# A change to a kernel

A Trainium2 kernel in Tile. Each change is traced through the code before it is run; then its result is given, and at the end why.

## The inputs

From the reference program:

~~~python
D_MODEL = 1024
BATCH = 1
SEQ = 1024
DEPTH = 1
CHUNK = 64
LEFT_CHUNKS = 8
BAND = (LEFT_CHUNKS + 1) * CHUNK
Q_BLOCK = 128
MLA_HEADS = 8
MLA_Q_RANK = 256
MLA_KV_RANK = 128
MLA_NOPE = 64
MLA_ROPE = 32
MLA_QK = MLA_NOPE + MLA_ROPE
MLA_V = 64
ROPE_THETA = 10000.0
CA_HEADS = 8
CA_HEAD_DIM = 64
REL_CLIP = 128
D_MIX = MLA_HEADS * MLA_V + CA_HEADS * CA_HEAD_DIM
D_IN = MLA_Q_RANK + MLA_KV_RANK + MLA_ROPE + 3 * CA_HEADS * CA_HEAD_DIM
D_FF = 2816
CONV_WIDTH = 3
N_MOD = 6
EPS = 1e-6
NEG_INF = -1e30
kernel_name = "hybrid_mla_chunkband_convffn_adaln"
_drawn_inputs = setup_inputs
def setup_inputs(seed: int = 0) -> dict:
    key = jax.random.key(seed)
    ks = jax.random.split(key, 24)
    f32 = jnp.float32
    def nrm(k, shape, fan_in):
        return jax.random.normal(k, shape, f32) * (fan_in ** -0.5)
    def gain(k, shape):
        return 1.0 + 0.05 * jax.random.normal(k, shape, f32)
    L = DEPTH
    x = jax.random.normal(ks[0], (BATCH, SEQ, D_MODEL), f32)
    c = jax.random.normal(ks[1], (BATCH, D_MODEL), f32)
    offsets = jax.random.randint(ks[2], (BATCH, 1), 0, 4096, dtype=jnp.int32)
    positions = (offsets + jnp.arange(SEQ, dtype=jnp.int32)[None, :]).astype(jnp.int32)
    return {
        "x": x,
        "c": c,
        "positions": positions,
        "w_ada": nrm(ks[3], (L, D_MODEL, N_MOD * D_MODEL), D_MODEL),
        "b_ada": 0.02 * jax.random.normal(ks[4], (L, N_MOD * D_MODEL), f32),
        "g_attn_norm": gain(ks[5], (L, D_MODEL)),
        "w_in": nrm(ks[6], (L, D_MODEL, D_IN), D_MODEL),
        "g_q_latent": gain(ks[7], (L, MLA_Q_RANK)),
        "g_kv_latent": gain(ks[8], (L, MLA_KV_RANK)),
        "w_q_up": nrm(ks[9], (L, MLA_Q_RANK, MLA_HEADS * MLA_QK), MLA_Q_RANK),
        "w_kv_up": nrm(ks[10], (L, MLA_KV_RANK, MLA_HEADS * (MLA_NOPE + MLA_V)), MLA_KV_RANK),
        "g_mla_q": gain(ks[11], (L, MLA_QK)),
        "g_mla_k": gain(ks[12], (L, MLA_QK)),
        "g_ca_q": gain(ks[13], (L, CA_HEAD_DIM)),
        "g_ca_k": gain(ks[14], (L, CA_HEAD_DIM)),
        "rel_bias": 0.5 * jax.random.normal(ks[15], (L, CA_HEADS, 2 * REL_CLIP + 1), f32),
        "w_out": nrm(ks[16], (L, D_MIX, D_MODEL), D_MIX),
        "g_mlp_norm": gain(ks[17], (L, D_MODEL)),
        "w_up": nrm(ks[18], (L, D_MODEL, 2 * D_FF), D_MODEL),
        "conv_w": nrm(ks[19], (L, CONV_WIDTH, 2 * D_FF), CONV_WIDTH),
        "conv_b": 0.02 * jax.random.normal(ks[20], (L, 2 * D_FF), f32),
        "w_down": nrm(ks[21], (L, D_FF, D_MODEL), D_FF),
    }
def setup_inputs(seed=0):
    import zlib
    import numpy as np
    out = dict(_drawn_inputs(seed))
    spreads = {}
    factors = {'g_attn_norm': 8.0,
     'g_q_latent': 8.0,
     'g_kv_latent': 5.771,
     'g_mla_q': 8.0,
     'g_mla_k': 8.0,
     'g_ca_q': 8.0,
     'g_ca_k': 8.0,
     'conv_b': 18.254,
     'g_mlp_norm': 6.295}
    for name, (base, spread) in spreads.items():
        noise = np.random.default_rng([zlib.crc32(name.encode()), seed]).standard_normal(out[name].shape)
        drawn = base * np.exp(spread * noise) if base else spread * noise
        out[name] = __import__('jax').numpy.asarray(drawn.astype(out[name].dtype))
    for name, factor in factors.items():
        out[name] = (out[name] * factor).astype(out[name].dtype)
    return out
~~~

## The kernel

This version passes the check below. Parts that the changes do not touch are left out, as marked.

~~~python
import math
from contextlib import ExitStack
import numpy as np
import concourse.bacc as bacc
import concourse.bass as bass
import concourse.tile as tile
from concourse import mybir
from concourse.bass_utils import run_bass_kernel_spmd
from concourse.masks import make_identity
F32 = mybir.dt.float32
F32R = mybir.dt.float32r
F16 = mybir.dt.float16
# ... lines 13 to 16 left out
AX = mybir.AxisListType
PSUM = bass.MemoryType.PSUM
MUL, ADD, SUB, MIN, MAX = ALU.mult, ALU.add, ALU.subtract, ALU.min, ALU.max
P = 128
D = 1024
S = 1024
NT = S // P
ND = D // P
# ... lines 25 to 27 left out
BIG = 1e30
QR, KVR, ROPE, NOPE, VD = 256, 128, 32, 64, 64
QK = NOPE + ROPE
HD = 64
# ... lines 32 to 44 stand in the diff
C_RB = 159
C_CV = 167
NC_PACK = C_CV + 44 * 4
TWO_PI = 2.0 * math.pi
# ... lines 49 to 51 left out
def layer_kernel(ctx, tc, I, out):
    nc = tc.nc
    pe, act, dve, pool, sp = nc.tensor, nc.scalar, nc.vector, nc.gpsimd, nc.sync
    def f32(ap):
        return ap.bitcast(F32)
    def scale_pool(o, i, s):
        pool.tensor_scalar(o, i, s, 1.0, op0=MUL, op1=MUL)
    def hi_of(eng, o, i):
        if eng == "a":
            act.activation(o, i, AF.Copy)
        elif eng == "p":
            pool.tensor_scalar(o, i, 1.0, 0.0, op0=MUL, op1=ADD)
        else:
            dve.tensor_copy(o, i)
    def lo_of(eng, o, i, hi):
        (pool if eng == "p" else dve).tensor_tensor(o, i, f32(hi), op=SUB)
    cst = ctx.enter_context(tc.tile_pool(name="cst", bufs=1))
    dram = ctx.enter_context(tc.tile_pool(name="dram", bufs=1, space=bass.MemoryType.DRAM))
    oT_d = dram.tile([ND, P, S], F32, name="oT_d")
    part_d = dram.tile([NT, P, D], F32, name="part_d")
    ga_d = dram.tile([P, D], F32, name="ga_d")
    x1_d = dram.tile([NT, P, D], F32, name="x1_d")
    g_d = dram.tile([NF, P, S], F32, name="g_d")
    pk = cst.tile([P, NC_PACK], F32, name="pk")
    sp.dma_start(pk[:], I["pack"])
    pos_i = cst.tile([P, NT], I32, name="pos_i")
    sp.dma_start(pos_i[:], I["pos"])
    ident = cst.tile([P, P], F32, name="ident")
    make_identity(nc, ident)
    ones = cst.tile([P, P], F32, name="ones")
# ... lines 82 to 87 stand in the diff
    gk_ca = cst.tile([P, 1], F32, name="gk_ca")
    dve.scalar_tensor_tensor(gk_ca[:], pk[:, C_CAQ:C_CAQ + 1], -(HD ** -0.5),
                             pk[:, C_CAK:C_CAK + 1], op0=MUL, op1=MUL)
    gk_m = cst.tile([P, 1], F32, name="gk_m")
    dve.scalar_tensor_tensor(gk_m[:QK], pk[:QK, C_MQ:C_MQ + 1], -(QK ** -0.5),
                             pk[:QK, C_MK:C_MK + 1], op0=MUL, op1=MUL)
    dve.memset(gk_m[NOPE:QK], -(QK ** -0.5))
    def rsqrt_mean(r, ss, n, cols=None):
        sc = ss if cols is None else ss[:, cols]
        pool.tensor_scalar(sc, sc, 1.0 / n, EPS, op0=MUL, op1=ADD)
        pool.tensor_tensor(r, ss, nhalf[:].to_broadcast(list(r.shape)), op=ALU.pow)
    right = tc.tile_pool(name="hw", bufs=1, side="right")
    hw = right.__enter__()
    att_pg = tc.tile_pool(name="apg", bufs=1, side="left")
    apg = att_pg.__enter__()
# ... lines 103 to 106 left out
    psA = tc.tile_pool(name="psA", bufs=1, space=PSUM)
    ps = psA.__enter__()
    startp = tc.tile_pool(name="start", bufs=1, side="left")
    st = startp.__enter__()
    def rtile(name, shape=(P, 512), dt=F32):
        return apg.tile(list(shape), dt, name=name, tag="R", bufs=4)
    def qtile(name):
        return apg.tile([P, 512], F32, name=name, tag="sq", bufs=2)
    def atile(name):
        return apg.tile([P, 256], F32, name=name, tag="A", bufs=3)
    def pgtile(shape, dt, name):
        return apg.tile(shape, dt, name=name, tag="pg", bufs=6)
    def gemm3(pt, pairs, start=True, stop=True):
        n = len(pairs)
        for i, (sh, sl, mh, ml) in enumerate(pairs):
            pe.matmul(pt, sh, mh, start=(start and i == 0), stop=False)
            pe.matmul(pt, sh, ml, start=False, stop=False)
            pe.matmul(pt, sl, mh, start=False, stop=(stop and i == n - 1))
    trail = []
    def gemm3_f(pt, pairs, step=GSTEP):
# ... lines 127 to 135 left out
    def load_w(name, src, ncol, he="a", ssw=None):
        tiles = []
        for k in range(ND):
            if ncol <= 256:
                w = hw.tile([P, 2, 256], F32R, name=f"{name}s{k}", tag="ws", bufs=16)
                hi, lo = w[:, 0, :ncol], w[:, 1, :ncol]
            else:
                wh = hw.tile([P, 512], F32R, name=f"{name}h{k}", tag="ws", bufs=16)
                wl = hw.tile([P, 512], F32R, name=f"{name}l{k}", tag="ws", bufs=16)
                hi, lo = wh[:, :ncol], wl[:, :ncol]
# ... lines 146 to 170 left out
    csb = st.tile([P, D], F32, name="csb")
    sp.dma_start(csb[:], I["c_rep"])
    act.activation(csb[:], csb[:], AF.Silu)
    bsc = st.tile([P, ND], F32, name="bsc")
    dve.tensor_scalar(bsc[:], pk[:, C_B + 8:C_B + 16], 1.0, None, op0=ADD)
    load_ada(0)
    for t in range(NT):
        xt = xs[t]
        junk = st.tile([P, D], mybir.dt.bfloat16, name=f"xj{t}", tag="hv", bufs=2)
        act.activation(junk[:], xt[:], AF.Square, accum_out=ssx[:, t:t + 1])
# ... lines 181 to 187 stand in the diff
            return buf[cnt[0] // 4 % 6][:, cnt[0] % 4]
        def rnd(src, q):
            o = T()
            dve.tensor_scalar(o, src, q, MAGIC, op0=MUL, op1=ADD)
            dve.tensor_scalar(o, o, MAGIC, None, op0=SUB)
            return o
        def fma(n, c, b):
            o = T()
            dve.scalar_tensor_tensor(o, n, c, b, op0=MUL, op1=ADD)
            return o
        p1 = _grid(TWO_PI, 2.0 ** -9)
# ... lines 199 to 212 left out
        nm = rnd(rem, 2.0 ** -8)
        lo = fma(nm, -(2.0 ** 8), rem)
        tot = reduce(lo)
        for n, w in ((nh, 2.0 ** 20), (nm, 2.0 ** 8)):
            c = w - round(w / TWO_PI) * TWO_PI
            c1 = _grid(c, 2.0 ** -9)
# ... lines 219 to 232 left out
        for tab, c0 in ((tabq, C_RQ), (tabk, C_RK)):
# ... lines 234 to 240 left out
    def mod_transpose(src, k, h, row, pspool, psum_tag, pb, hpool, tag, tmp, nbuf, heng, leng):
        pt = pspool.tile([P, 512], F32, name=f"ht_ps{row}_{k}_{h}", tag=psum_tag, bufs=pb)
        for j in range(4):
            pe.transpose(pt[:, j * P:(j + 1) * P], src(j), ident[:])
        pg = hpool.tile([P, 2, 512], F32R, name=f"hT{row}_{k}_{h}", tag=tag, bufs=nbuf)
        a, b = modT[:, row, k:k + 1], modT[:, row + 1, k:k + 1]
        v = tmp.tile([P, 512], F32, name=f"hv{row}_{k}_{h}", tag="hv", bufs=2)
        if heng == "a":
            act.activation(pg[:, 0], pt[:], AF.Identity, scale=a, bias=b)
        act.activation(v[:], pt[:], AF.Identity, scale=a, bias=b)
        if heng != "a":
            hi_of(heng, pg[:, 0], v[:])
        lo_of(leng, pg[:, 1], v[:], pg[:, 0])
# ... lines 254 to 260 stand in the diff
        tmp = cst.tile([P, 1], F32, name=f"adat{d}", tag="adat", bufs=2)
        for i, (init, o) in enumerate(((bsc[:, d:d + 1], tmp[:]), (pk[:, C_B + d:C_B + d + 1], modT[:, 1, d:d + 1]))):
            w = wada[2 * d + i]
            dve.tensor_tensor_reduce(w[:], w[:], csb[:], 1.0, init, MUL, ADD, accum_out=o)
        dve.tensor_tensor(modT[:, 0, d:d + 1], tmp[:], pk[:, C_GA + d:C_GA + d + 1], op=MUL)
        for h in range(2):
            hT[d, h] = mod_transpose(lambda j: xs[4 * h + j][:, d * P:(d + 1) * P], d, h, 0, ps, ("T", "pv")[h], 1,
                                     hw, "hT", st, 16, "ap"[h], "pv"[h])
# ... lines 269 to 277 stand in the diff
    def pow2_scale(nm, ssw, b2, n, fac):
        t = cst.tile([P, 3, ND], F32, name=f"vs{nm}")
        dve.tensor_tensor(t[:, 0, :n], ssw, b2, op=MUL)
        pt = ps.tile([P, 512], F32, name=f"vsp{nm}", tag="mm", bufs=2)
        pe.matmul(pt[:, :n], ones[:], t[:, 0, :n], start=True, stop=True)
        dve.tensor_reduce(t[:, 1, 0:1], pt[:, :n], axis=AX.X, op=ADD)
        dve.tensor_scalar(t[:, 1, 0:1], t[:, 1, 0:1], fac, 1e-30, op0=MUL, op1=ADD)
        pool.tensor_tensor(t[:, 1, 1:2], t[:, 1, 0:1], nhalf[:], op=ALU.pow)
        ab = cst.tile([P, 2], F32, name=f"vab{nm}")
        dve.tensor_scalar(t[:, 2, 0:1].bitcast(I32), t[:, 1, 1:2].bitcast(I32), 0x7F800000, None, op0=ALU.bitwise_and)
        dve.reciprocal(t[:, 2, 1:2], t[:, 2, 0:1])
# ... lines 289 to 295 stand in the diff
    hb2 = cst.tile([P, ND], F32, name="hb2")
    dve.tensor_tensor(hb2[:], modT[:, 0, :], modT[:, 0, :], op=MUL)
    dve.scalar_tensor_tensor(hb[:], hb[:], 1.0 / D, hb2[:], op0=MUL, op1=ADD)
    gb2 = cst.tile([P, 1], F32, name="gb2")
    dve.tensor_tensor(gb2[:], pk[:, C_GKL:C_GKL + 1], pk[:, C_GKL:C_GKL + 1], op=MUL)
    def qk_norm(src_psum, nm, qn, j0):
        raw = rtile(f"raw{nm}")
        act.activation(raw[:], src_psum, AF.Copy)
        sq = qtile(f"sq{nm}")
        act.activation(sq[:], raw[:], AF.Square)
        ss = cst.tile([P, 8], F32, name=f"ss{nm}", tag="ss", bufs=4)
        r = cst.tile([P, 8], F32, name=f"r{nm}", tag="rr", bufs=4)
        dve.tensor_reduce(ss[:], sq[:].rearrange("p (a b) -> p a b", a=8), axis=AX.X, op=ADD)
        rsqrt_mean(r[:], ss[:], HD)
        pool.tensor_tensor(qn[:, j0:j0 + 2, :].rearrange("p t (a b) -> p (t a) b", a=4),
                           raw[:].rearrange("p (a b) -> p a b", a=8),
                           r[:].unsqueeze(2).to_broadcast([P, 8, HD]), op=MUL)
    def proj2(pt, t0, w, ncol):
        for i in range(2):
            h, j = divmod(t0 + i, 4)
            sl = slice(j * P, (j + 1) * P)
            yield from gemm3_f(pt[:, i * ncol:(i + 1) * ncol],
                               [(hT[k, h][:, 0, sl], hT[k, h][:, 1, sl]) + w[k] for k in range(ND)])
    qns, vts = {}, {}
    def f_qk(p):
        w = load_w(f"wq{p}_", I["w_qk"][p], 256)
        for h in range(2):
            qns[p, h] = pgtile([P, 4, 256], F32, f"qn{p}_{h}")
        for t in range(0, NT, 2):
# ... lines 325 to 330 stand in the diff
        for t in range(0, NT, 2):
# ... lines 332 to 352 stand in the diff
                acc = atile(f"aacc{m}_{n}")
                c0 = m * D + n * 256
                for k in range(ND):
                    w = atile(f"aw{m}_{n}_{k}")
                    sp.dma_start(w[:], I["w_ada"][k * P:(k + 1) * P, c0:c0 + 256])
                    if k == 0:
                        dve.tensor_scalar(acc[:], w[:], cs[:, 0:1], None, op0=MUL)
                    else:
                        dve.scalar_tensor_tensor(acc[:], w[:], cs[:, k:k + 1], acc[:], op0=MUL, op1=ADD)
# ... lines 362 to 365 left out
                pt = ps.tile([P, 512], F32, name=f"p_ada{m}_{n}", tag="mm", bufs=2)
# ... lines 367 to 380 left out
    def gate_bcast(pt, acc, c0, w, alloc):
        br = alloc(f"brow{c0}")
# ... lines 383 to 395 left out
    def f_m():
        w = load_w("wm_", I["w_m"], NM)
        lat = {}
        for t in range(NT):
            h, j = divmod(t, 4)
            sl = slice(j * P, (j + 1) * P)
            pt = ps.tile([P, 512], F32, name=f"mp_{t}", tag="mm", bufs=2)
# ... lines 403 to 407 left out
            r = cst.tile([P, 2], F32, name=f"mr_{t}", tag="rr", bufs=4)
            act.activation(sq[:, :QR], raw[:, :QR], AF.Square, accum_out=ss[:, 0:1])
            act.activation(sq[:, QR:QR + KVR], raw[:, QR:QR + KVR], AF.Square, accum_out=ss[:, 1:2])
            act.activation(sq[:, QR + KVR:NM], raw[:, QR + KVR:NM], AF.Square, accum_out=ssr[:, t:t + 1])
            pool.tensor_scalar(ss[:, 0:1], ss[:, 0:1], 1.0 / QR, EPS, op0=MUL, op1=ADD)
            rsqrt_mean(r[:], ss[:], KVR, cols=slice(1, 2))
            pool.tensor_scalar(raw[:, :QR], raw[:, :QR], r[:, 0:1], 1.0, op0=MUL, op1=MUL)
            pool.tensor_scalar(raw[:, QR:QR + KVR], raw[:, QR:QR + KVR], r[:, 1:2], 1.0, op0=MUL, op1=MUL)
            rope_apply(kr[:, t:t + 1, :], raw[:, QR + KVR:NM].unsqueeze(1), tabk, t, 1, raw[:, NM:NM + 64])
# ... lines 417 to 423 stand in the diff
                    gain = pk[:, C_GQL + b:C_GQL + b + 1]
                    act.activation(pg[:, 0], ptt[:], AF.Copy, scale=gain)
                    dve.scalar_tensor_tensor(pg[:, 1], ptt[:], gain, f32(pg[:, 0]), op0=MUL, op1=SUB)
                    latT[b, h] = pg
                    yield 436
    G = {}
    def g4(shape, dt, name):
        return G["4"].tile(shape, dt, name=name, tag="G4", bufs=8)
    def g3(shape, dt, name):
        return G["3"].tile(shape, dt, name=name, tag="G3", bufs=16)
    mq, mk, mv = {}, {}, {}
    def f_up(gr):
        if gr == 0:
            right.__exit__(None, None, None)
            for i in "4v3":
                G["cm" + i] = tc.tile_pool(name="gp" + i, bufs=1, side="right", reuse_waits="tile")
# ... lines 440 to 448 left out
        raw = qtile(f"wkr{gr}")
# ... lines 450 to 452 left out
        act.activation(junk[:, 0:256].rearrange("p (a b) -> p a b", a=4),
                       raw[:].rearrange("p (a b) -> p a b", a=4)[:, :, NOPE:], AF.Square, accum_out=ssw[:])
        vscale["m", gr] = pow2_scale(f"m{gr}", ssw[:], gb2[:], 1, float(KVR))
        sc = vscale["m", gr][0]
        wk = g4([P, 2, 512], F32R, f"wk{gr}")
        hi_of("a", wk[:, 0], raw[:])
        lo_of("p", wk[:, 1], raw[:], wk[:, 0])
        for t in range(NT):
            h, j = divmod(t, 4)
            sl = slice(j * P, (j + 1) * P)
# ... lines 463 to 469 stand in the diff
            raw = rtile(f"uqr{gr}_{t}")
            act.activation(raw[:, :384], pt[:, :384], AF.Copy)
            sq = qtile(f"usq{gr}_{t}")
            act.activation(sq[:, :384], raw[:, :384], AF.Square)
            ss = cst.tile([P, 4], F32, name=f"uss{gr}_{t}", tag="ss", bufs=4)
            r = cst.tile([P, 4], F32, name=f"ur{gr}_{t}", tag="rr", bufs=4)
            dve.tensor_reduce(ss[:], sq[:, :384].rearrange("p (a b) -> p a b", a=4), axis=AX.X, op=ADD)
            rsqrt_mean(r[:], ss[:], QK)
            q_t = mq[gr, t // 2][:, t % 2]
            dve.tensor_tensor(q_t, raw[:, :384].rearrange("p (a b) -> p a b", a=4),
                              r[:].unsqueeze(2).to_broadcast([P, 4, QK]), op=MUL)
            rope_apply(q_t[:, :, NOPE:], q_t[:, :, NOPE:], tabq, t, 4, raw[:, 0:256])
            pt = ps.tile([P, 512], F32, name=f"ku{gr}_{t}", tag="mm", bufs=2)
            yield from gemm3_f(pt[:], [(latT[2, h][:, 0, sl], latT[2, h][:, 1, sl], wk[:, 0], wk[:, 1])])
            p4 = pt[:].rearrange("p (a b) -> p a b", a=4)
# ... lines 485 to 493 stand in the diff
            r = cst.tile([P, 4], F32, name=f"kr{gr}_{t}", tag="rr", bufs=4)
            dve.tensor_reduce(ss[:], s3, axis=AX.X, op=ADD)
            pool.tensor_tensor(ss[:], ss[:], ssr[:, t:t + 1].to_broadcast([P, 4]), op=ADD)
            rsqrt_mean(r[:], ss[:], QK)
            k_t = mk[gr, t // 2][:, t % 2]
            dve.tensor_tensor(k_t[:, :, 0:NOPE], r3, r[:].unsqueeze(2).to_broadcast([P, 4, NOPE]), op=MUL)
            pool.tensor_tensor(k_t[:, :, NOPE:], kr[:, t:t + 1, :].to_broadcast([P, 4, ROPE]),
# ... lines 501 to 512 left out
    def f_oca():
        for n in range(2):
            ws = load_wo(4, n, "a", "p")
            for t in range(NT):
                lo = rtile(f"cl{t}_{n}", (P, 4, P), F32R)
                hi = rtile(f"ch{t}_{n}", (P, 4, P), F32R)
                sp.dma_start(f32(lo[:]), oT_d[4:8, :, t * P:(t + 1) * P].rearrange("k p t -> p k t"))
                hi_of("a", hi[:], f32(lo[:]))
                lo_of("p", lo[:], f32(lo[:]), hi[:])
                pt = ps.tile([P, 512], F32, name=f"oc{t}_{n}", tag="mm", bufs=2)
                yield from gemm3_f(pt[:], [(hi[:, k], lo[:, k], ws[k][:, 0], ws[k][:, 1]) for k in range(4)])
# ... lines 524 to 670 stand in the diff
        return u
    fillers = [("v0", f_v(0)), ("qk1", f_qk(1)), ("qk2", f_qk(2)), ("v1", f_v(1)), ("qk3", f_qk(3)),
               ("m", f_m()), ("up0", f_up(0)), ("up1", f_up(1)), ("oca", f_oca())]
    done = set()
    side = [f_ada()]
    nside = [0]
    def fill_step():
        while fillers:
            key, gen = fillers[0]
            try:
                c = next(gen)
            except StopIteration:
                done.add(key)
                fillers.pop(0)
                continue
            if key not in ("v0", "up0", "up1", "oca"):
                nside[0] += c
                while nside[0] > 2000:
# ... lines 689 to 692 left out
    def need(keys):
        for k in keys:
            while k not in done:
                fill_step()
                if not fillers:
                    break
    debt = [0.0]
    def pace(cost, ratio):
        debt[0] += cost * ratio
        while debt[0] > 0:
            c = fill_step()
            if c is None:
# ... lines 705 to 727 stand in the diff
    wo = [load_wo(0, n, "a", "v" if n else "p") for n in range(2)]
    att.__exit__(None, None, None)
    att_pg.__exit__(None, None, None)
    psA.__exit__(None, None, None)
    G["cm3"].__exit__(None, None, None)
    G["cmv"].__exit__(None, None, None)
# ... lines 734 to 746 left out
        pt = ps2.tile([P, 512], F32, name=f"ht_ps2_{k}_{h}", tag="hT", bufs=2)
# ... lines 748 to 752 left out
    def bpage(nm, k, v, le):
        pg = hpools[-1].tile([P, 2, 512], F32R, name=f"{nm}_{k}")
# ... lines 755 to 762 left out
    for t in range(NT):
        lo = gb.tile([P, 4, P], F32R, name=f"ol{t}", tag="ol", bufs=3)
        hi = gb.tile([P, 4, P], F32R, name=f"oh{t}", tag="oh", bufs=3)
# ... lines 766 to 770 left out
        pa = gb.tile([P, D], F32, name=f"pa{t}", tag="pa", bufs=3)
        sp.dma_start(pa[:], part_d[t])
        pt = ps2.tile([P, 1024], F32, name=f"op{t}", tag="op", bufs=3)
# ... lines 774 to 814 left out
        return mp.tile(list(shape), dt, name=name, tag=tag, bufs=MB[tag])
# ... lines 816 to 835 left out
    def product(pt, w, b):
        for k in range(4):
            sh, sl = w[:, 0, k * P:(k + 1) * P], w[:, 1, k * P:(k + 1) * P]
            pg = B[b, k]
# ... lines 840 to 849 left out
    def ff_tile(j):
        raw = []
# ... lines 852 to 856 left out
        p1, p5, p6 = (bank(n, f"{n}_{j}") for n in ("p1", "p5", "p6"))
# ... lines 858 to 919 left out
def _inputs(a):
# ... lines 921 to 929 left out
    inv = np.array([1.0, 0.5623413324356079, 0.3162277638912201, 0.17782793939113617, 0.10000000149011612,
# ... lines 931 to 933 left out
    rb = f("rel_bias")
    cw, cb = f("conv_w"), f("conv_b")
    conv = np.stack([cw[0], cw[1], cw[2], cb], 0).reshape(4, 44, P).transpose(2, 1, 0).reshape(P, 176)
    pack = np.concatenate([
        cols(a["c"][0]), cols(f("g_attn_norm")), cols(f("g_mlp_norm")), cols(f("b_ada")),
        cols(f("g_q_latent")), cols(f("g_kv_latent")),
        np.tile(f("g_ca_q"), 2)[:, None], np.tile(f("g_ca_k"), 2)[:, None],
        pad(f("g_mla_q")), pad(f("g_mla_k")), rep(inv),
        rep(f("g_mla_q")[NOPE:]), rep(f("g_mla_k")[NOPE:]), rep(rb[:, 256]), conv], axis=1)
    q, kk = np.arange(P)[:, None], np.arange(256)[None, :]
    idx = np.clip(q + P - kk, -128, 128) + 128
# ... lines 945 to 947 left out
    v = ca[:, :, 2].reshape(ND, P, 2, 256).transpose(2, 1, 0, 3)
    wa = f("w_ada")
    wa_a = np.stack([wa[:, D:2 * D], wa[:, :D]], 1).reshape(D, 2, ND, P).transpose(2, 1, 3, 0)
# ... lines 951 to 957 stand in the diff
        "w_out": f("w_out"),
        "w_up": f("w_up").reshape(ND, P, 2 * NF, P).transpose(2, 1, 0, 3),
        "w_down": f("w_down"),
    }
    return {k: np.ascontiguousarray(v) for k, v in d.items()}
def build(arrays):
    nc = bacc.Bacc("TRN2", target_bir_lowering=False, num_devices=1)
    I = {k: nc.dram_tensor(k, v.shape, mybir.dt.from_np(v.dtype), kind="ExternalInput").ap()
# ... lines 966 to 976 left out
~~~

## The check

Each version is built for the chip and then run in the instruction-level simulator with its race detector on. The run must end, and the outputs must be finite and agree with the reference within bounds. A version can fail by a data race, a semaphore race, a deadlock, NaN or inf, wrong values, a read of memory that it has not written, or a refusal by the build. The simulator fills memory that was never written with NaN and refuses most reads of bytes that still belong to an earlier tile. Tile gives a tile its slot at its first write; tiles of one tag take their slots in the order in which the code first writes them, while other ready work may be reordered; a deadlock over slots is found when the kernel is built.

## Change 1, to the kernel above

~~~diff
--- before.py
+++ after.py
@@ -32,13 +32,12 @@
 NM = QR + KVR + ROPE
 GRP = 2
 GSTEP, LAG = 2, 4
-DEPTH = 3
-OFF_S, OFF_P, OFF_V = 400, 200, 200
-P_BUFS, HL_BUFS, PT_BUFS, TB = 3, 3, 3, 1
-MODE_C = "1111"
-MODE_M = "1111"
-PSCALE, VSCALE = 2.0 ** 15, 2.0 ** 14
-R_CA, R_MLA = 1.9, 0.5
+DEPTH = 2
+OFF_S, OFF_V = 400, 200
+TB = 1
+HI_ON, HL_BUFS = "pa", 3
+PSCALE, VSCALE = 2.0 ** 4, 2.0 ** 14
+R_CA, R_MLA = 1.35, 0.45
 C_C, C_GA, C_GM, C_B, C_GQL, C_GKL = 0, 8, 16, 24, 72, 74
 C_CAQ, C_CAK, C_MQ, C_MK = 75, 76, 77, 78
 C_INV, C_RQ, C_RK = 79, 95, 127
@@ -82,6 +81,8 @@
     pool.memset(ones[:], 1.0)
     nhalf = cst.tile([P, 1], F32, name="nhalf")
     pool.memset(nhalf[:], -0.5)
+    nlps = cst.tile([P, 1], F32, name="nlps")
+    pool.memset(nlps[:], -math.log(PSCALE))
     modT = cst.tile([P, 4, ND], F32, name="modT")
     cs = cst.tile([P, ND], F32, name="cs")
     act.activation(cs[:], pk[:, C_C:C_C + ND], AF.Silu)
@@ -181,7 +182,7 @@
         rsqrt_mean(rx[:, t:t + 1], ssx[:, t:t + 1], D)
         dve.tensor_scalar(xt[:], xt[:], rx[:, t:t + 1], None, op0=MUL)
     def rope_tables():
-        buf = [apg.tile([P, 4, NT, 16], F32, name=f"rt{i}", tag="v16", bufs=6) for i in range(6)]
+        buf = [st.tile([P, 4, NT, 16], F32, name=f"rt{i}") for i in range(6)]
         cnt = [-1]
         def T():
             cnt[0] += 1
@@ -254,7 +255,9 @@
         return pg
     hT = {}
     wqk = load_w("wq0_", I["w_qk"][0], 256)
-    qk0 = [ps.tile([P, 1024], F32, name=f"qk0_{i}", tag="S", bufs=2) for i in range(2)]
+    qk0s = ps.tile([P, 1024], F32, name="qk0_s", tag="S", bufs=1)
+    qk0t = [ps.tile([P, 512], F32, name=f"qk0_{i}", tag="ST", bufs=2) for i in range(2)]
+    qk0 = [qk0s[:, :512], qk0s[:, 512:], qk0t[0][:], qk0t[1][:]]
     for d in range(ND):
         if d + 1 < ND:
             load_ada(d + 1)
@@ -269,9 +272,10 @@
         for t in range(NT):
             h, j = divmod(t, 4)
             sl = slice(j * P, (j + 1) * P)
-            gemm3(qk0[h][:, j * 256:(j + 1) * 256],
+            gemm3(qk0[t // 2][:, (j % 2) * 256:(j % 2 + 1) * 256],
                   [(hT[d, h][:, 0, sl], hT[d, h][:, 1, sl]) + wqk[d]], start=(d == 0 and j % 2 == 0), stop=(d == ND - 1 and j % 2 == 1))
     startp.__exit__(None, None, None)
+    act.preload_act_table_set("natural_log_exp_and_others")
     att = tc.tile_pool(name="att", bufs=1, side="left", reuse_waits="tile")
     at = att.__enter__()
     vscale = {}
@@ -289,7 +293,7 @@
         dve.tensor_scalar(t[:, 2, 1:2], t[:, 2, 1:2], 1.0001, None, op0=MUL)
         dve.tensor_scalar(t[:, 2, 1:2].bitcast(I32), t[:, 2, 1:2].bitcast(I32), 0x7F800000, None, op0=ALU.bitwise_and)
         dve.tensor_scalar(ab[:, 0:1], t[:, 2, 0:1], VSCALE, None, op0=MUL)
-        dve.tensor_scalar(ab[:, 1:2], t[:, 2, 1:2], 1.0 / (VSCALE * PSCALE), None, op0=MUL)
+        dve.tensor_scalar(ab[:, 1:2], t[:, 2, 1:2], 1.0 / VSCALE, None, op0=MUL)
         return ab[:, 0:1], ab[:, 1:2]
     hb = cst.tile([P, ND], F32, name="hb")
     dve.tensor_tensor(hb[:], modT[:, 1, :], modT[:, 1, :], op=MUL)
@@ -325,6 +329,16 @@
             pt = ps.tile([P, 512], F32, name=f"ipq{p}_{t}", tag="mm", bufs=2)
             yield from proj2(pt, t, w, 256)
             qk_norm(pt[:], f"{p}_{t}", qns[p, t // 4], t % 4)
+    def v_tile(pl, name, tag, bufs):
+        v = pl.tile([P, 4, 2, 3, 64], F16, name=name, tag=tag, bufs=bufs)
+        pool.memset(v[:, :, 0, 1], 1.0)
+        pool.memset(v[:, :, 1, 1], 0.0)
+        return v
+    def v_set(v, x, src, sc):
+        hi, lo = v[:, x, 0, 0:3:2], v[:, x, 1, 0:3:2]
+        act.activation(hi, src, AF.Copy, scale=sc)
+        for c in range(2):
+            dve.scalar_tensor_tensor(lo[:, c], src[:, c], sc, hi[:, c], op0=MUL, op1=SUB)
     def f_v(pp):
         ssw = cst.tile([P, ND], F32, name=f"ssw{pp}")
         w = load_w(f"wv{pp}_", I["w_v"][pp], 256, ssw=ssw)
@@ -332,21 +346,19 @@
             h, j = divmod(t, 4)
             if j == 0:
                 for i in range(2):
-                    vts[2 * pp + i, h] = apg.tile([P, 4, 2, 2, 64], F16, name=f"v{2 * pp + i}_{h}", tag="v16", bufs=6)
+                    vts[2 * pp + i, h] = v_tile(at, f"v{2 * pp + i}_{h}", "v16", 6)
             pt = ps.tile([P, 512], F32, name=f"ipv{pp}_{t}", tag="mm", bufs=2)
             yield from proj2(pt, t, w, 256)
             if t == 0:
                 vscale["c", pp] = pow2_scale(f"c{pp}", ssw[:], hb[:], ND, 2.0 * D)
                 sc = vscale["c", pp][0]
             for i in range(2):
-                vt = vts[2 * pp + i, h][:, j:j + 2]
                 src = pt[:].rearrange("p (t q a b) -> p t q a b", t=2, q=2, a=2)[:, :, i]
-                act.activation(vt[:, :, :, 0, :], src, AF.Copy, scale=sc)
-                dve.scalar_tensor_tensor(vt[:, :, :, 1, :], src, sc, vt[:, :, :, 0, :], op0=MUL, op1=SUB)
+                v_set(vts[2 * pp + i, h], slice(j, j + 2), src, sc)
     for h in range(2):
         qns[0, h] = pgtile([P, 4, 256], F32, f"qn0_{h}")
         for j in range(0, 4, 2):
-            qk_norm(qk0[h][:, j * 256:(j + 2) * 256], f"0_{4 * h + j}", qns[0, h], j)
+            qk_norm(qk0[2 * h + j // 2], f"0_{4 * h + j}", qns[0, h], j)
     def f_ada():
         for m in (2, 3, 4):
             for n in range(4):
@@ -417,7 +429,7 @@
             lat[t] = raw
             if j == 3:
                 for b in range(3):
-                    ptt = ps.tile([P, 512], F32, name=f"lt_ps{h}_{b}", tag="T", bufs=TB)
+                    ptt = ps.tile([P, 512], F32, name=f"lt_ps{h}_{b}", tag="mm", bufs=2)
                     for jj in range(4):
                         pe.transpose(ptt[:, jj * P:(jj + 1) * P], lat[4 * h + jj][:, b * P:(b + 1) * P], ident[:])
                     pg = pgtile([P, 2, 512], F32R, f"latT{h}_{b}")
@@ -463,7 +475,7 @@
             if t % 2 == 0:
                 mq[gr, t // 2] = g3([P, 2, 4, QK], F32, f"qn{gr}_{t}")
                 mk[gr, t // 2] = g3([P, 2, 4, QK], F32, f"kn{gr}_{t}")
-                mv[gr, t // 2] = G["v"].tile([P, 2, 4, 2, 64], F16, name=f"vt{gr}_{t}", tag="Gv", bufs=8)
+                mv[gr, t // 2] = v_tile(G["v"], f"vt{gr}_{t}", "Gv", 8)
             pt = ps.tile([P, 512], F32, name=f"qu{gr}_{t}", tag="mm", bufs=2)
             yield from gemm3_f(pt[:, :384], [(latT[k, h][:, 0, sl], latT[k, h][:, 1, sl], wq[k][:, 0, :384], wq[k][:, 1, :384])
                                 for k in range(2)])
@@ -485,9 +497,8 @@
             raw = rtile(f"kraw{gr}_{t}")
             r3 = raw[:, :256].rearrange("p (a b) -> p a b", a=4)
             act.activation(r3, p4[:, :, 0:NOPE], AF.Copy)
-            v_t = mv[gr, t // 2][:, t % 2]
-            act.activation(v_t[:, :, 0, :], p4[:, :, NOPE:], AF.Copy, scale=sc)
-            dve.scalar_tensor_tensor(v_t[:, :, 1, :], p4[:, :, NOPE:], sc, v_t[:, :, 0, :], op0=MUL, op1=SUB)
+            v_set(mv[gr, t // 2], slice(2 * (t % 2), 2 * (t % 2) + 2),
+                  p4[:, :, NOPE:].rearrange("p (c o) b -> p c o b", c=2), sc)
             s3 = raw[:, 256:512].rearrange("p (a b) -> p a b", a=4)
             act.activation(s3, r3, AF.Square)
             ss = cst.tile([P, 4], F32, name=f"kss{gr}_{t}", tag="ss", bufs=4)
@@ -524,147 +535,206 @@
                 o = qtile(f"co{t}_{n}")
                 act.activation(o[:], pt[:], AF.Copy)
                 sp.dma_start(part_d[t][:, n * 512:(n + 1) * 512], o[:])
-    def qk_page(src, name, rows, tag, bufs, gain):
-        pt = ps.tile([P, 512], F32, name=f"{name}_ps", tag="T", bufs=TB)
+    NK, NQ = 3, 2
+    kts = [at.tile([P, 2, 512], F32R, name=f"kt{i}") for i in range(NK)]
+    qts = [at.tile([P, 2, 512], F32R, name=f"qt{i}") for i in range(NQ)]
+    identr = at.tile([P, P], F32R, name="identr")
+    dve.tensor_copy(identr[:], ident[:])
+    mk_q = at.tile([P, P], F32R, name="mk_q")
+    mk_k = at.tile([P, P], F32R, name="mk_k")
+    for m_ in (mk_q, mk_k):
+        pool.memset(f32(m_[:]), 0.0)
+    pool.memset(f32(mk_q[0:1, 0:64]), 1.0)
+    pool.memset(f32(mk_q[32:33, 64:128]), 1.0)
+    pool.memset(f32(mk_k[32:33, 0:64]), BIG)
+    mz = at.tile([P, QK + 4], F32, name="mz")
+    for x in kts:
+        pool.memset(f32(x[64:65, 1]), 1.0)
+    pool.memset(mz[:], 0.0)
+    def turned(src, rows, nm):
+        pt = ps.tile([P, 512], F32, name=f"{nm}_ps", tag="T", bufs=TB)
         for j in range(4):
             pe.transpose(pt[:rows, j * P:(j + 1) * P], src(j), ident[:])
-        pg = at.tile([P, 2, 512], F32R, name=name, tag=tag, bufs=bufs)
-        if gain is None:
-            act.activation(pg[:rows, 0], pt[:rows], AF.Copy)
-            dve.tensor_tensor(pg[:rows, 1], pt[:rows], f32(pg[:rows, 0]), op=SUB)
-        else:
-            act.activation(pg[:rows, 0], pt[:rows], AF.Copy, scale=gain)
-            dve.scalar_tensor_tensor(pg[:rows, 1], pt[:rows], gain, f32(pg[:rows, 0]), op0=MUL, op1=SUB)
-        return pg
+        return pt
+    cnt = [0]
+    biases = {}
+    kpages = {}
+    def load_bias(hd):
+        rb = pk[:, C_RB + hd:C_RB + hd + 1]
+        raw = at.tile([P, 256], F32, name=f"biasg{hd}", tag="br", bufs=1)[:]
+        sp.dma_start(raw, I["bias"][hd])
+        bg = at.tile([P, 256], F32R, name=f"bg{hd}", tag="bg", bufs=1)
+        dve.tensor_scalar(bg[:], raw, rb, -1.0, op0=SUB, op1=MUL)
+        pool.memset(f32(bg[0:64, 192:256]), BIG)
+        raw = at.tile([P, 256], F32, name=f"biast{hd}", tag="br", bufs=1)[:]
+        sp.dma_start(raw, I["bias_t"][hd])
+        dve.tensor_scalar(raw, raw, rb, -1.0, op0=SUB, op1=MUL)
+        pool.memset(raw[64:128, 0:64], BIG)
+        bt = at.tile([P, 2, 256], F32R, name=f"bt{hd}", tag="bt", bufs=1)
+        hi_of("a", bt[:, 0], raw)
+        lo_of("p", bt[:, 1], raw, bt[:, 0])
+        biases[hd] = bg, bt
     class Unit:
-        def __init__(u, nm, base, rows, pages, vst, g, band, bias, odd, dst_d, vs):
-            u.nm, u.base, u.rows, u.pages, u.vst, u.g = nm, base, rows, pages, vst, g
-            u.band, u.bias, u.odd, u.dst_d, u.vs = band, bias, odd, dst_d, vs
-            u.pt = {}
-        def scores(u, i):
-            qpg, kpgs = u.pages()
-            bias = u.bias() if u.band else None
+        def __init__(u, n, nm, g, band, odd, vst, dst_d, vs):
+            u.n, u.nm, u.g, u.band, u.odd, u.vst, u.dst_d, u.vs = n, nm, g, band, odd, vst, dst_d, vs
+            u.q = qts[n % NQ]
+            u.k = kts[n % NK]
+            kpages[nm, g] = u.k
+            u.row, u.slot = (64, 1) if band else (QK, 0)
+            order = [0, 1, 2, 3] if g == 0 else ([3, 4, 2, 5, 1, 6, 0, 7] if band else list(range(8)))
+            u.blocks = [(b, max(b, 4 * g), min(b + 4, 4 * g + 3) if band else 4 * g + 3) for b in order]
+            u.hl = {}
+        def kpage(u, b):
+            return kpages[u.nm, b // 4]
+        def guard(u, j):
+            i = 4 * u.g + j
             lo = max(0, i - 4) if u.band else 0
             n = (i - lo + 1) * P
-            nm = f"{u.nm}_{i}"
-            rsum = cst.tile([P, 1], F32, name=f"rs{nm}", tag="rsum", bufs=4)
-            ri = cst.tile([P, 1], F32, name=f"ri{nm}", tag="ri", bufs=4)
+            n0 = max(0, min(4, i + 1) - lo) * P
+            n1 = n - n0
+            c0 = 512 - n0 if n1 else 0
+            segs = [(c0, lo * P, n0, 0)] if n0 else []
+            if n1:
+                segs.append((512, max(lo, 4) * P - 512, n1, 1))
+            q = slice(j * P, (j + 1) * P)
+            rows = P if u.band else QK
             with tc.high_priority(offset=OFF_S):
-                s = ps.tile([P, 1024], F32, name=f"s{nm}", tag="S", bufs=2)
-                n0 = max(0, min(4, i + 1) - lo) * P
-                n1 = n - n0
-                c0 = 512 - n0 if n1 else 0
-                segs = [(c0, lo * P, n0, 0)] if n0 else []
-                if n1:
-                    segs.append((512, max(lo, 4) * P - 512, n1, 1))
-                q = slice((i % 4) * P, (i % 4 + 1) * P)
-                rs_ = slice(u.base, u.base + u.rows)
-                for a in range(2):
-                    for c, ko, w, kh in segs:
-                        for b in range(2 - a):
-                            last = pe.matmul(s[:, c:c + w], qpg[rs_, a, q], kpgs[kh][rs_, b, ko:ko + w],
-                                             start=(a == 0 and b == 0), stop=(a == 1))
+                s = ps.tile([P, 1024], F32, name=f"s{u.nm}_{i}", tag="S", bufs=1)
+                last = None
+                for x, (c, ko, w, kh) in enumerate(segs):
+                    last = pe.matmul(s[:, c:c + w], u.q[:rows, 0, q], kpages[u.nm, kh][:rows, 0, ko:ko + w],
+                                     start=True, stop=True)
+                if u.band:
+                    bg = biases[u.hd][0]
+                    w = min(n, 256)
+                    pc = [(c0 + n - w, 256 - w, w)] if (n1 == 0 or n1 >= 256) else \
+                        [(c0 + n - 256, 0, 128), (c0 + n - 128, 128, 128)]
+                    for c, bo, w in pc:
+                        last = pe.matmul(s[:, c:c + w], identr[:], bg[:, bo:bo + w], start=False, stop=True,
+                                         skip_group_check=True)
                 trail.append(last.ins)
-                sv = s[:, c0:c0 + n]
-                m = cst.tile([P, 1], F32, name=f"m{nm}", tag="m", bufs=4)
                 if u.band:
                     if i >= 4:
-                        dve.memset(sv[64:128, 0:64], BIG)
-                    w = min(n, 256)
-                    if n > 256:
-                        m0 = cst.tile([P, 1], F32, name=f"m0{nm}", tag="m0", bufs=4)
-                        dve.tensor_reduce(m0[:], sv[:, :n - 256], axis=AX.X, op=MIN)
-                        init = m0[:]
-                    else:
-                        init = 3e38
-                    dve.tensor_tensor_reduce(sv[:, n - w:n], sv[:, n - w:n], bias[:, 256 - w:256], 1.0, init,
-                                             ADD, MIN, accum_out=m[:])
+                        dve.memset(s[64:128, c0:c0 + 64], BIG)
                 else:
-                    dve.memset(sv[0:64, n - 64:n], BIG)
-                    dve.tensor_reduce(m[:], sv, axis=AX.X, op=MIN)
-                pieces = [(0, n)] if n <= 640 else [(0, 512), (512, n)]
-                if n <= 640:
-                    pr = at.tile([P, 640], F32, name=f"P{nm}", tag="P", bufs=P_BUFS)
+                    dve.memset(s[0:64, c0 + n - 64:c0 + n], BIG)
+                dve.tensor_reduce(mz[:, QK + j:QK + j + 1], s[:, c0:c0 + n], axis=AX.X, op=MIN)
+            return sum(w / 2.4 + 12 for _, _, w, _ in segs) + (110 if u.band else 0)
+        def mrow(u):
+            r = u.row
+            with tc.high_priority(offset=OFF_S):
+                pt = turned(lambda j: mz[:, QK + j - r:QK + j + 1], r + 1, f"mr{u.nm}_{u.g}")
+                act.activation(u.q[r:r + 1, u.slot], pt[r:r + 1], AF.Identity, scale=-1.0, bias=nlps[r:r + 1])
+            return 4 * 110
+        def st(u, x):
+            b, t0, t1 = u.blocks[x]
+            w = (t1 - t0 + 1) * P
+            kt = u.kpage(b)
+            kc = slice((b % 4) * P, (b % 4 + 1) * P)
+            qc = slice((t0 - 4 * u.g) * P, (t0 - 4 * u.g) * P + w)
+            nm = f"{u.nm}_{u.g}_{b}"
+            r = u.row
+            with tc.high_priority(offset=OFF_S):
+                s = ps.tile([P, 512], F32, name=f"t{nm}", tag="ST", bufs=2)
+                todo = []
+                if u.band:
+                    todo.append((0, w, kt[:, 0, kc], u.q[:, 0, qc]))
+                    todo.append((0, w, kt[:r + 1, 1, kc], u.q[:r + 1, 1, qc]))
+                    if b >= t0:
+                        bt = biases[u.hd][1]
+                        wb = min(256, w)
+                        todo += [(0, wb, identr[:], bt[:, a, :wb]) for a in range(2)]
+                    elif b + 1 >= t0:
+                        bt = biases[u.hd][1]
+                        todo += [(0, P, identr[:], bt[:, a, P:2 * P]) for a in range(2)]
+                    if t1 == b + 4:
+                        todo.append((w - P, w, mk_k[:], mk_q[:]))
                 else:
-                    pr = pgtile([P, 1024], F32, f"P{nm}")
-                act.activation(pr[:, :n], sv, AF.Exp, bias=m[:], scale=-1.0, accum_out=rsum[:, 0:1])
-            with tc.high_priority(offset=OFF_P):
-                dve.reciprocal(ri[:], rsum[:, 0:1])
-                dve.tensor_scalar(ri[:], ri[:], PSCALE, None, op0=MUL)
-                u.pt[i] = []
-                for x, (p0, p1) in enumerate(pieces):
-                    w = p1 - p0
-                    hl = at.tile([P, 1280], F16, name=f"hl{nm}_{x}", tag="HL", bufs=HL_BUFS)
-                    pp = pr[:, p0:p1]
-                    cnt[0] += 1
-                    mode = (MODE_C if u.band else MODE_M)[cnt[0] % 4]
-                    if mode == "2":
-                        scale_pool(pp, pp, ri[:])
-                        act.activation(hl[:, :w], pp, AF.Copy)
-                        pool.tensor_tensor(hl[:, w:2 * w], pp, hl[:, :w], op=SUB)
-                    else:
-                        if mode == "1":
-                            scale_pool(hl[:, :w], pp, ri[:])
-                        else:
-                            act.activation(hl[:, :w], pp, AF.Copy, scale=ri[:])
-                        dve.scalar_tensor_tensor(hl[:, w:2 * w], pp, ri[:], hl[:, :w], op0=MUL, op1=SUB)
-                    tt = at.tile([P, 10, P], F16, name=f"PT{nm}_{x}", tag="PT", bufs=PT_BUFS)
-                    sp.dma_start_transpose(tt[:, :2 * w // P, :], hl[:, :2 * w])
-                    u.pt[i].append((tt, lo + p0 // P, w // P))
-            return sum(3 * max(107, w / 2.4) for _, _, w, _ in segs)
-        def values(u, i):
-            if i % 4 == 0:
-                u.pv = ps.tile([P, 512], F32, name=f"pv{u.nm}_{u.g}", tag="pv", bufs=1)
-            c = slice((i % 4) * P, (i % 4 + 1) * P)
-            todo = [(lo + j, tt[:, h * nk + j, :]) for tt, lo, nk in u.pt[i] for j in range(nk) for h in range(2)]
+                    todo.append((0, w, kt[:r + 1, 0, kc], u.q[:r + 1, 0, qc]))
+                    todo.append((0, w, kt[:r, 0, kc], u.q[:r, 1, qc]))
+                    todo.append((0, w, kt[:r, 1, kc], u.q[:r, 0, qc]))
+                    if b >= t0:
+                        todo.append((0, P, mk_k[:], mk_q[:]))
+                todo.append(todo.pop(1))
+                for y, (c0, c1, l, m) in enumerate(todo):
+                    last = pe.matmul(s[:, c0:c1], l, m, start=(y == 0), stop=(y == len(todo) - 1))
+                trail.append(last.ins)
+                p = at.tile([P, 512], F32, name=f"p{nm}", tag="P", bufs=2)
+                act.activation(p[:, :w], s[:, :w], AF.Exp, scale=-1.0)
+                hl = at.tile([P, 2, 512], F16, name=f"hl{nm}", tag="HL", bufs=HL_BUFS)
+                cnt[0] += 1
+                if HI_ON[cnt[0] % len(HI_ON)] == "a":
+                    act.activation(hl[:, 0, :w], s[:, :w], AF.Exp, scale=-1.0)
+                else:
+                    hi_of("p", hl[:, 0, :w], p[:, :w])
+                dve.tensor_tensor(hl[:, 1, :w], p[:, :w], hl[:, 0, :w], op=SUB)
+                u.hl[x] = hl
+            return sum(max(107, (c1 - c0) / 2.4 + 12) for c0, c1, _, _ in todo)
+        def val(u, x):
+            b, t0, t1 = u.blocks[x]
+            w = (t1 - t0 + 1) * P
+            c = slice((t0 - 4 * u.g) * P, (t0 - 4 * u.g) * P + w)
+            v, y = u.vst(b)
+            w1, w2 = (v[:, y, a, u.odd:u.odd + 2].rearrange("p c b -> p (c b)") for a in range(2))
+            hl = u.hl.pop(x)
             with tc.high_priority(offset=OFF_V):
-                for x, (j, mov) in enumerate(todo):
-                    last = pe.matmul(u.pv[:, c], u.vst(j), mov, start=(x == 0), stop=(x == len(todo) - 1))
+                if x == 0:
+                    u.pv = ps.tile([P, 512], F32, name=f"pv{u.nm}_{u.g}", tag="pv", bufs=1)
+                end = x == len(u.blocks) - 1
+                pe.matmul(u.pv[:, c], w1, hl[:, 0, :w], start=(x == 0), stop=False)
+                pe.matmul(u.pv[:, c], w1, hl[:, 1, :w], start=False, stop=False)
+                last = pe.matmul(u.pv[:, c], w2, hl[:, 0, :w], start=False, stop=end)
                 trail.append(last.ins)
-                if i % 4 == 3:
-                    sb = at.tile([P, 512], F32, name=f"sb{u.nm}_{u.g}", tag="sb", bufs=1)
-                    dst = at.tile([P, 512], F32, name=f"o{u.nm}_{u.g}", tag="o", bufs=1)
+                if end:
+                    ri = at.tile([P, 512], F32, name=f"ri{u.nm}_{u.g}", tag="ri", bufs=1)
                     r0, r1 = (slice(64, 128), slice(0, 64)) if u.odd else (slice(0, 64), slice(64, 128))
-                    inv = vscale[u.vs][1]
-                    act.activation(sb[r0], u.pv[r1], AF.Copy, scale=inv[r1])
-                    dve.scalar_tensor_tensor(dst[r0], u.pv[r0], inv[r0], sb[r0], op0=MUL, op1=ADD)
-                    sp.dma_start(u.dst_d[r0, u.g * 512:(u.g + 1) * 512], dst[r0])
-            return 56 * len(todo)
-    cnt = [0]
-    biases = {}
-    def load_bias(hd):
-        b = apg.tile([P, 256], F32, name=f"bias{hd}", tag="bias", bufs=2)
-        sp.dma_start(b[:], I["bias"][hd])
-        dve.tensor_scalar(b[:], b[:], pk[:, C_RB + hd:C_RB + hd + 1], -1.0, op0=SUB, op1=MUL)
-        dve.memset(b[0:64, 192:256], BIG)
-        biases[hd] = b
-    pages = {}
-    def ca_unit(p, g, o):
+                    act.activation(ri[r0], u.pv[r1], AF.Ln)
+                    act.activation(ri[r0], ri[r0], AF.Exp, scale=-1.0)
+                    dve.scalar_tensor_tensor(ri[r0], u.pv[r0], vscale[u.vs][1][r0], ri[r0], op0=MUL, op1=MUL)
+                    sp.dma_start(u.dst_d[:, u.g * 512:(u.g + 1) * 512], ri[r0])
+            return 3 * (w / 2.4 + 3)
+    def ca_unit(n, p, o, g):
+        u = Unit(n, f"c{p}{o}", g, True, o, lambda b: (vts[p, b // 4], b % 4),
+                 oT_d[4 + p][64 * o:64 * o + 64], ("c", p // 2))
+        u.hd = 2 * p + o
         def prep():
-            if g == 0:
-                load_bias(2 * p + o)
-            if o == 0:
-                q = qk_page(lambda j: qns[p, g][:, j, 0:128], f"q{p}_{g}", P, "Q", 2, None)
-                k = qk_page(lambda j: qns[p, g][:, j, 128:256], f"k{p}_{g}", P, "K", 3, gk_ca[:])
-                pages["c", p, g] = (q, k)
-        u = Unit(f"c{p}{o}", 64 * o, 64,
-                 lambda: (pages["c", p, g][0], [pages["c", p, i][1] for i in range(g + 1)]),
-                 lambda j: vts[p, j // 4][:, j % 4, o].rearrange("p a b -> p (a b)"),
-                 g, True, lambda: biases[2 * p + o], o, oT_d[4 + p], ("c", p // 2))
+            with tc.high_priority(offset=OFF_S):
+                if g == 0:
+                    load_bias(u.hd)
+                qn = qns[p, g]
+                head = lambda off: lambda j: qn[:, j, off + 64 * o:off + 64 * o + 64]
+                pt = turned(head(0), 64, f"q{p}{o}_{g}")
+                act.activation(u.q[0:64, 0], pt[0:64], AF.Copy)
+                act.activation(u.q[64:128, 0], pt[0:64], AF.Copy)
+                dve.tensor_tensor(u.q[0:64, 1], pt[0:64], f32(u.q[0:64, 0]), op=SUB)
+                pt = turned(head(128), 64, f"k{p}{o}_{g}")
+                gk = gk_ca[0:64]
+                act.activation(u.k[0:64, 0], pt[0:64], AF.Copy, scale=gk)
+                hi_of("p", u.k[0:64, 1], f32(u.k[0:64, 0]))
+                dve.scalar_tensor_tensor(u.k[64:128, 0], pt[0:64], gk, f32(u.k[0:64, 0]), op0=MUL, op1=SUB)
+            return 8 * 110
         u.prep = prep
         u.need = [f"qk{p}"] if p else []
         u.needv = [f"v{p // 2}"]
         return u
-    def mla_unit(gr, hh, g):
-        o = hh % 2
+    def mla_unit(n, gr, hh, g):
+        u = Unit(n, f"m{gr}{hh}", g, False, hh % 2,
+                 lambda b: (mv[gr, b // 2], 2 * (b % 2) + hh // 2),
+                 oT_d[2 * gr + hh // 2][64 * (hh % 2):64 * (hh % 2) + 64], ("m", gr))
         def prep():
-            q = qk_page(lambda j: mq[gr, (4 * g + j) // 2][:, j % 2, hh, :], f"mq{gr}{hh}_{g}", QK, "Q", 2, None)
-            k = qk_page(lambda j: mk[gr, (4 * g + j) // 2][:, j % 2, hh, :], f"mk{gr}{hh}_{g}", QK, "K", 3, gk_m[:QK])
-            pages[gr, hh, g] = (q, k)
-        u = Unit(f"m{gr}{hh}", 0, QK,
-                 lambda: (pages[gr, hh, g][0], [pages[gr, hh, i][1] for i in range(g + 1)]),
-                 lambda j: mv[gr, j // 2][:, j % 2, hh].rearrange("p a b -> p (a b)"),
-                 g, False, None, o, oT_d[2 * gr + hh // 2], ("m", gr))
+            with tc.high_priority(offset=OFF_S):
+                if gr == hh == g == 0:
+                    pool.memset(f32(mk_k[32:33, 0:64]), 0.0)
+                    pool.memset(f32(mk_k[0:1, 64:128]), BIG)
+                pt = turned(lambda j: mq[gr, (4 * g + j) // 2][:, j % 2, hh, :], QK, f"mq{gr}{hh}_{g}")
+                act.activation(u.q[:QK, 0], pt[:QK], AF.Copy)
+                dve.tensor_tensor(u.q[:QK, 1], pt[:QK], f32(u.q[:QK, 0]), op=SUB)
+                pt = turned(lambda j: mk[gr, (4 * g + j) // 2][:, j % 2, hh, :], QK, f"mk{gr}{hh}_{g}")
+                if gr == 0 and hh < 2:
+                    pool.memset(f32(u.k[QK:QK + 1, 0]), 1.0)
+                act.activation(u.k[:QK, 0], pt[:QK], AF.Copy, scale=gk_m[:QK])
+                dve.scalar_tensor_tensor(u.k[:QK, 1], pt[:QK], gk_m[:QK], f32(u.k[:QK, 0]), op0=MUL, op1=SUB)
+            return 8 * 110
         u.prep = prep
         u.need = [f"up{gr}"] if g == 0 else ["up1"]
         u.needv = []
@@ -705,23 +775,45 @@
                 debt[0] = 0.0
                 return
             debt[0] -= c
-    units = [ca_unit(p, g, o) for p in range(4) for g in range(2) for o in range(2)]
-    units += [mla_unit(gr, hh, g) for gr in range(2) for hh in range(4) for g in range(2)]
-    tiles = [(u, i) for u in units for i in range(4 * u.g, 4 * u.g + 4)]
+    specs = [(ca_unit, p, o, g) for p in range(4) for o in range(2) for g in range(2)]
+    specs += [(mla_unit, gr, hh, g) for gr in range(2) for hh in range(4) for g in range(2)]
+    units = [f(n, *x) for n, (f, *x) in enumerate(specs)]
+    U = len(units)
+    late = []
+    def ready(u):
+        need(u.need)
+        return u.prep()
+    def value():
+        u, x = late.pop(0)
+        if x == 0:
+            need(u.needv)
+        return u.val(x)
     for _ in range(16):
         fill_step()
-    for n in range(len(tiles) + DEPTH):
-        if n < len(tiles):
-            u, i = tiles[n]
-            if i % 4 == 0:
-                need(u.need)
-                u.prep()
-            pace(u.scores(i), R_CA if u.band else R_MLA)
-        if n >= DEPTH:
-            u, i = tiles[n - DEPTH]
-            if i % 4 == 0:
-                need(u.needv)
-            pace(u.values(i), R_CA if u.band else R_MLA)
+    ready(units[0])
+    for j in range(4):
+        units[0].guard(j)
+    units[0].mrow()
+    ready(units[1])
+    for n, u in enumerate(units):
+        tasks = []
+        if n + 1 < U:
+            v = units[n + 1]
+            tasks += [lambda j=j, v=v: v.guard(j) for j in range(4)] + [v.mrow]
+        if n + 2 < U:
+            tasks.append(lambda v=units[n + 2]: ready(v))
+        nb = len(u.blocks)
+        ratio = R_CA if u.band else R_MLA
+        for x in range(nb):
+            cost = u.st(x)
+            late.append((u, x))
+            if len(late) > DEPTH:
+                cost += value()
+            while len(tasks) > 6 * (nb - 1 - x) // nb:
+                cost += tasks.pop(0)()
+            pace(cost, ratio)
+    while late:
+        pace(value(), R_MLA)
     need(["oca"])
     for _ in side[0]:
         pass
@@ -951,7 +1043,7 @@
     d = {
         "c_rep": rep(a["c"][0]), "pack": pack, "pos": np.ascontiguousarray(a["positions"][0].reshape(NT, P).T),
         "x": a["x"][0], "w_ada": wa, "b_ada": a["b_ada"],
-        "bias": rb[:, idx],
+        "bias": rb[:, idx], "bias_t": rb[:, np.clip(kk - q, -128, 128) + 128],
         "w_qk": qk, "w_v": v, "w_ada_a": wa_a, "w_m": w_in[:, :NM].reshape(ND, P, NM).transpose(1, 0, 2),
         "w_qu": f("w_q_up").reshape(2, P, 2, 384).transpose(2, 1, 0, 3),
         "w_kvu": f("w_kv_up").reshape(P, 2, 512).transpose(1, 0, 2),
~~~

### Trace

1. The diff, hunk by hunk.
- Constants: `DEPTH` 2, `PSCALE` 2^4, new ratios, `HI_ON`.
- `nlps`: a [P,1] constant, -ln(PSCALE).
- Rope buffers move from `apg` to `st`.
- `qk0` becomes one two-bank "S" tile and two one-bank "ST" tiles. The four 512-column pieces are indexed by `t // 2`.
- A table preload is added. `ab[:,1]` loses PSCALE.
- `v_tile`/`v_set`: V is [P,4,2,3,64] fp16 with a ones plane in the middle. Tags "v16" (6) and "Gv" (8).
- `lt_ps` moves to tag "mm".
- Attention is rewritten: three fixed K pages `kts`, two fixed Q pages `qts`, masks `mk_q`/`mk_k`, `mz`, `biases`, and `Unit` with guard, mrow, st and val.
- A driver interleaves six tasks of later units with the blocks of unit n.
- Input `bias_t` is added.

2. PSUM banks: S 2x1, ST 1x2, mm 1x2, T 1, pv 1 give 8 of 8. For `qk0`, t=7 gives index 3, columns 256..511, and each bank takes `start` only at d=0 and even j. The odd-j group first writes columns whose bits were cleared by that start. The Trainium skill's PSUM page says such a write overwrites. Closed.

3. V layout. `v[:, x, 0, 0:3:2]` is [P,2,2,64], matching src `p t a b`. Odd 0 takes planes 0..1 (value, ones) and odd 1 takes planes 1..2 (ones, value). The `pv` rows r0 hold values and r1 the sum. In the low part the middle plane is 0. `val` computes Ln of the sum, Exp of its negative, then the product with one PSUM input. Legal and consistent. For MLA, head hh sits at `2*(b%2)+hh//2`, plane 2*(hh%2), as `v_set` writes it.

4. Score algebra, band. `q[0:64,0]` and `q[64:128,0]` both hold q_hi. `k[0:64,0]` holds k_hi and `k[64:128,0]` k_lo. Slot 1 rows 0..63 hold q_lo against k_hi, and row 64 holds the guard against the 1.0 from `pool.memset(f32(x[64:65, 1]), 1.0)`. The guard is -m - ln PSCALE, so p = 16 exp(-(s-m)), at most about 16 when m is the true minimum. Starts are 0, 32, 64 and 96. `mz` is zeroed before its first transpose, and column QK+j lands on row r. Closed for a matching q and m.

5. fp16 headroom. p enters `hl` as fp16. It stays finite only while the score exceeds the guarded maximum by less than ln(65504/16), about 8.3. This depends on the guard and the q page belonging to the same unit.

6. Bias tiles. `bt` has one buffer. `load_bias(1)` comes in `ready(units[2])`, during unit 0, while unit 1 still reads bt0. Is that a slot cycle? The bt1 write waits for unit 1's st. Those use S, T, ST, P and HL tiles that come earlier in their tags or that do not need bt1, and `ready(units[3])` loads no bias. Other ready work may go ahead, so no cycle shows. bg0 is last read by unit 1's guards, which are popped before `ready(units[2])`. The "br" tiles are freed once bg1 and bt1 are formed.

7. K page reuse. Unit n+2 writes `kts[(n+2)%3]`, which is also unit n-1's page, read by unit n when g=1. When is `ready(units[n+2])` called? The loop is `while len(tasks) > 6 * (nb - 1 - x) // nb`. For nb=4 the limits are 4, 3, 1, 0, so the sixth task runs after st(3). For nb=8 they are 42//8=5, 36//8=4, 30//8=3, 24//8=3, 18//8=2, 12//8=1, 6//8=0, 0. The sixth task runs at x=6, before st(7). Band order [3,4,2,5,1,6,0,7] makes x=6 block 0 and x=7 block 7. Block 7 is in unit n's own page. MLA x=7 is block 7 too. K pages close.

8. Q page reuse. `u.q = qts[n % NQ]` with NQ=2, so unit n+2 shares unit n's page. By step 7, with nb=8, `ready(units[n+2])` comes at x=6, and then `u.st(7)` is issued. Take n=1 (head 0, g=1): at x=6 unit 3's prep (head 1, g=1) runs `act.activation(u.q[0:64, 0], pt[0:64], AF.Copy)`, the copy to rows 64..127, and the write of `u.q[0:64, 1]`, all into `qts[1]`. Unit 1's st(7) is b=7, t0=t1=7, w=128, qc=384..511, and reads `u.q[:, 0, qc]`. These are fixed tiles, so no new slot separates them. The dependency tracking follows program order, so the read gets head 1's queries. High priority does not remove that dependency. Followed to the failure.

9. What st(7) then computes: head 1's queries against head 0's keys, with row 64 of slot 1 still holding head 0's guard, because mrow(3) comes in unit 2. Size of the scores: `g_ca_q` and `g_ca_k` are about 8 each, the normalised vectors have 64 entries of unit mean square, and the factor is 1/8. The standard deviation is about 8·8·8/8 = 64. The guard is the maximum over about 600 keys, near 195 with spread above 20. The foreign maximum over 64 to 128 keys is near 155 with similar spread. An excess above 8.3 is expected for several percent of queries, and there are 128 such queries in each of 8 CA heads, unit 15 included: its page is overwritten by unit 17.

10. Consequence. For such an element `act.activation(hl[:, 0, :w], s[:, :w], AF.Exp, scale=-1.0)`, or the pool copy, exceeds fp16 range. The high part becomes inf. `dve.tensor_tensor(hl[:, 1, :w], p, hl0, op=SUB)` gives finite minus inf = -inf. `val` accumulates inf and -inf against the same column of `w1`: NaN, in the sum row too. If the conversion clamped instead, the values would be finite but wrong. The Trainium skill does not say how an overflowing fp16 write is rounded.

11. `mk_k`. Unit 16's prep rewrites it (`pool.memset(f32(mk_k[32:33, 0:64]), 0.0)` and the row 0 BIG) under `gr == hh == g == 0`. It is called during unit 14, after st(3). Unit 15 (band, g=1) then uses `mk_k` for blocks 3, 2, 1 and 0, where t1 == b+4, so it gets the MLA mask: wrong keys masked, out-of-band keys admitted with no guard over them. A second certain fault, met later.

12. MLA ones row: n=16..19 give kts 1, 2, 0, 1, all set at row 96, and later preps write only rows 0..95. Closed.

13. Ranking. No space, legality or slot fault was established. The q overwrite occurs on every schedule, from unit 1 on, and the `mk_k` overwrite follows at unit 15. Both are ordered accesses, hence not races. With guards that do not match their scores, spread 64 and only 8.3 of fp16 headroom, infinity and then NaN should be met first. Finite wrong values are the alternative.

Verdict before the run: it produces NaN or inf (chance of passing: 4 in 100).

### Result

The version produced NaN or inf.

~~~text
NonfiniteError: dt.float32@tc00_1_7_1650_set:[[512, 128], [1, 128]]_acted has 1 nonfinite elements, 0.006103515625%
~~~

## Trying a fix

Step 8 found this. `tc00_1_7` is the score tile of unit 1, block 7; 1 of its 128 × 128 activated values, 0.0061 percent, is nonfinite, in the `Exp` reads of step 10. Preparation must follow the last `st`; step 11's mask rewrite must move to unit 17's preparation.

~~~diff
--- before.py
+++ after.py
@@ -724,5 +724,5 @@
         def prep():
             with tc.high_priority(offset=OFF_S):
-                if gr == hh == g == 0:
+                if gr == hh == 0 and g == 1:
                     pool.memset(f32(mk_k[32:33, 0:64]), 0.0)
                     pool.memset(f32(mk_k[0:1, 64:128]), BIG)
@@ -810,5 +810,5 @@
             if len(late) > DEPTH:
                 cost += value()
-            while len(tasks) > 6 * (nb - 1 - x) // nb:
+            while len(tasks) > (6 * (nb - 1 - x) + nb - 1) // nb:
                 cost += tasks.pop(0)()
             pace(cost, ratio)
~~~

For eight blocks the limits become 6, 5, 4, 3, 3, 2, 1, 0; for four they become 5, 3, 2, 0. Preparation of unit n+2 always follows unit n's last score block. Unit 17 is prepared after unit 15's block 7 and before unit 16's first block, so both masks match. No tile grows. The remaining risk is a slot cycle from the shifted order, or an accuracy or overlap fault in the parts of the rewritten attention not yet reached. Chance of passing: 77 in 100.

The patched version produced NaN or inf.

~~~text
NonfiniteError: oT_d_60 has 8192 nan elements, 12.5%
~~~

### A second try, on top of the first

The first fault is gone; another one that it hid now shows. `oT_d_60` names the DRAM tile that `f_oca` reads as 4 × 128 × 128 = 65536 values. Its 8192 NaN values, 12.5 percent, are 64 × 128: one head's rows for one token tile, likely unwritten. `oca` follows `up1` in `fillers`, and `fill_step` continues into it on `StopIteration`; nothing makes it wait for the chunk-band outputs. Unit 15's store is issued only by its last `val`, inside unit 16, because `late` holds 2 blocks, while `ready(units[17])` already forces `up1` through. The change's new pacing and order let `f_oca` read before a store of head 7, unit 14's or 15's. Tile cannot order a read after a write that the program issues later. The repair must queue `oca` after unit 15's last `val`; a changed ratio would leave that to luck.

~~~diff
--- before.py
+++ after.py
@@ -741,5 +741,5 @@
         return u
     fillers = [("v0", f_v(0)), ("qk1", f_qk(1)), ("qk2", f_qk(2)), ("v1", f_v(1)), ("qk3", f_qk(3)),
-               ("m", f_m()), ("up0", f_up(0)), ("up1", f_up(1)), ("oca", f_oca())]
+               ("m", f_m()), ("up0", f_up(0)), ("up1", f_up(1))]
     done = set()
     side = [f_ada()]
@@ -788,5 +788,8 @@
         if x == 0:
             need(u.needv)
-        return u.val(x)
+        cost = u.val(x)
+        if u.n == 15 and x == len(u.blocks) - 1:
+            fillers.append(("oca", f_oca()))
+        return cost
     for _ in range(16):
         fill_step()
~~~

All 16 chunk-band units store before `f_oca` exists, so each of its reads of `oT_d[4:8]` follows its writes in program order. The filler order stays the same, and `need(["oca"])` comes after unit 15's last value, so the work is still completed. No tile or buffer is added. The empty `fillers` list before the append is likely handled by `pace`. What remains is a late fault in the MLA half or beyond, or a slot cycle from the moved filler. Chance of passing: 80 in 100.

The patched version passed the check.

The run confirms that both orders together pass; neither last-try hunk nor the mask move was tested alone, and the patched version was not run on a chip. The patch cures the faults: it issues unit n+2's preparation after unit n's last score block, and it gives up the earlier start of `f_oca`, also for the token tiles whose stores were already issued. In try 1, "in the `Exp` reads of step 10" is false: block 7 has `cnt[0]` 12, so its only activation writes fp32 `p`. Try 2's "likely handled by `pace`" rests on the left-out end of `fill_step`; `pace` itself is printed, and it clears `debt[0]` and returns when it gets `None`.

## Why change 1 failed

The deciding rule comes from the code: a fixed tile that is read after a later unit's write, in program order, returns the later data. Before the change, `qk_page` made a new tile for every page under tags "Q" and "K", so a new page waited for the last reader of its slot and no unit's read could return a later page's data.

For block 7, `HI_ON[12 % 2]` is "p". Likely one score beat its guard by more than about 88.7 - 2.8 = 85.9, which gives inf in the fp32 `p`.

The second fault falls under a rule of the same kind: a read waits only for writes that the program issued before it. Before the change nothing in the printed lines held `oca` back either. Its place at the end of `fillers`, together with the old ratios and order, likely kept it late enough.

A chip that executes the first order would also use the wrong queries, so it is harmed (not run).

The trace in hindsight. The verdict was right, and step 8 decided it. Step 10 offers `act.activation(hl[:, 0, :w], ...)` or the pool copy for the overflow. Each pair of g=0 and g=1 units makes 4 + 8 = 12 `st` calls, so block 7 of a band g=1 unit has an even `cnt[0]`, and that activation never runs for it. The overflow likely came one instruction before the fp16 copy, in `p`, so step 10 is false where it takes fp16 as the first overflow.

Step 9's "several percent" above 8.3 is an estimate that no run shows. Step 6's doubt is settled, since the program was built. Step 11's `mk_k` fault is real by the code, but no run reached it unmended.

Step 13 counts two faults, and the trace never follows `fillers` to `f_oca`. The second run showed that gap.

To carry over. When later units' preparation is interleaved with the current unit's blocks over fixed rotating pages, find the loop trip at which the prep is issued and check that every read of the page it overwrites comes before it. Do the same for filler work that reads what the units store: each of its reads must be issued after the stores of the bytes it reads.
